# A change to a kernel

A Trainium2 kernel in Tile for eight cores. Each change is traced through the code before it is run; then its result is given, and at the end why.

## The inputs

From the reference program:

~~~python
D_MODEL = 1024
BATCH = 1
SEQ = 256
DEPTH = 2
N_META = 16
N_EVEN = (DEPTH + 1) // 2
N_ODD = DEPTH // 2
EPS = 1e-6
CONV_CH = D_MODEL // 2
CONV_WIDTH = 31
SB_HEADS = 8
SB_HEAD_DIM = 64
SB_WIDTH = SB_HEADS * SB_HEAD_DIM
Q_BLOCK = 128
EVEN_IN = 2 * CONV_CH + 3 * SB_WIDTH
EVEN_MIX = CONV_CH + SB_WIDTH
LRU_WIDTH = 1408
LRU_BLOCKS = 16
LRU_BLOCK_DIM = LRU_WIDTH // LRU_BLOCKS
LRU_CONV_WIDTH = 4
LRU_C = 8.0
D_FF = 2688
N_EXPERTS = 8
TOP_K = 2
D_FF_EXPERT = 3584
kernel_name = 'hybrid_conv_stickbreak_rglru_moe'
~~~

The reference program's inputs, by name, type and shape, before any split over the cores:

~~~text
x: bfloat16 [1, 256, 1024]
meta_tokens: bfloat16 [16, 1024]
mix_norm_even: bfloat16 [1, 1024]
w_in_even: bfloat16 [1, 1024, 2560]
conv_w: bfloat16 [1, 31, 512]
conv_b: bfloat16 [1, 512]
conv_ln_g: bfloat16 [1, 512]
conv_ln_b: bfloat16 [1, 512]
q_norm_g: bfloat16 [1, 64]
k_norm_g: bfloat16 [1, 64]
w_out_even: bfloat16 [1, 1024, 1024]
ffn_norm_even: bfloat16 [1, 1024]
ffn_w_gate: bfloat16 [1, 1024, 2688]
ffn_w_up: bfloat16 [1, 1024, 2688]
ffn_w_down: bfloat16 [1, 2688, 1024]
mix_norm_odd: bfloat16 [1, 1024]
w_in_odd: bfloat16 [1, 1024, 2816]
lru_conv_w: bfloat16 [1, 4, 1408]
lru_conv_b: bfloat16 [1, 1408]
gate_r_w: bfloat16 [1, 16, 88, 88]
gate_r_b: bfloat16 [1, 1408]
gate_i_w: bfloat16 [1, 16, 88, 88]
gate_i_b: bfloat16 [1, 1408]
lru_lambda: bfloat16 [1, 1408]
w_out_odd: bfloat16 [1, 1408, 1024]
ffn_norm_odd: bfloat16 [1, 1024]
router_w: bfloat16 [1, 1024, 8]
moe_w_gate: bfloat16 [1, 8, 1024, 3584]
moe_w_up: bfloat16 [1, 8, 1024, 3584]
moe_w_down: bfloat16 [1, 8, 3584, 1024]
~~~

## The kernel

This version passes the check below. Parts that the changes do not touch are left out, as marked.

~~~python
import numpy as np
import ml_dtypes
import concourse.bass as bass
from concourse import mybir
AF = mybir.ActivationFunctionType
ALU = mybir.AluOpType
BF = mybir.dt.bfloat16
F32 = mybir.dt.float32
I32 = mybir.dt.int32
U16 = mybir.dt.uint16
FH = mybir.dt.float16
EPS = 1e-6
GROUPS = [list(range(8))]
ALL = ("core_a", "core_b", "hbm")
PAIRS = ("core_a", "core_b")
LNEXP = "natural_log_exp_and_others"
T = 272
NT = 34
CAP = 256
NF = 14
TP = 36
TT = 8 * TP
# ... lines 23 to 36 left out
        "w_out_odd": (None, ALL, None),
        "moe_w_gate": (None, PAIRS, None, "hbm"),
        "moe_w_up": (None, PAIRS, None, "hbm"),
        "moe_w_down": (None, PAIRS, "hbm", None),
    }
def _constants():
    p = np.arange(128)[:, None]
    q = np.arange(128)[None]
    cols = {}
    cols["bd64"] = np.where(p // 64 == q // 64, 1.0 / 64, 0.0)
    c = np.arange(432)[None]
    base = np.where(c < 272, 0, np.where(c < 416, 272, 416))
    cols["mask"] = np.where(p >= c - base, -30000.0, 0.0)
    cols["nu"] = np.where(p >= q, -1.0, 0.0)
    cols["id2"] = (p % 64 == np.arange(64)[None]).astype(np.float32)
    cols["iota"] = np.broadcast_to(np.arange(1, CAP + 1)[None], (128, CAP)).astype(np.float32)
    j = np.arange(3)[None] * 12 + p % 12
    cols["valid"] = ((j < NT) & ~((p < 12) & (j < 16))).astype(np.float32)
    cols["us"] = (p < q).astype(np.float32)
    off, arrays, o = {}, [], 0
    for k, v in cols.items():
        off[k] = (o, v.shape[1])
        o += v.shape[1]
        arrays.append(v)
    return off, np.concatenate(arrays, axis=1).astype(ml_dtypes.bfloat16), np.eye(128).astype(ml_dtypes.bfloat16)
def kernel(tc, ins, outs):
    nc = tc.nc
    sy, ac, ve, po, pe = nc.sync, nc.scalar, nc.vector, nc.gpsimd, nc.tensor
    out = outs[0]
    pid = nc.partition_id()
    pair2 = pid // 2 * 2
    SYNC = mybir.DependencyInfo(mybir.DependencyClass.Sync, mybir.DependencyReason.DATA)
# ... lines 69 to 71 left out
    def after(late, early):
        tc.add_manual_dep(late.ins, early.ins.name, SYNC, reason="pace")
    with (
        tc.sbuf_pool(name="cst", bufs=1) as cst,
        tc.sbuf_pool(name="big", bufs=1) as big,
        tc.psum_pool(name="ps", bufs=7) as psp,
        tc.psum_pool(name="pw", bufs=1) as pswarm,
        tc.manual_schedule(),
    ):
        def bank(dt=F32):
            return psp.tile([128, 512 if dt == F32 else 1024], dt, name="bank")
        MU, MD, R0 = 57344, 2 * 57344, 3 * 57344
        LAY = {
            "wo": MD, "xt": MD + 16384, "win": MD + 22528, "xT": MD + 27648,
            "fg": MD + 32768, "fu": MD + 38144, "fd": MD + 43520, "wio": MD + 22528,
            "dl": MD + 55296, "woo": 49152, "junk2": 53248, "rbs": 106496, "agn": 107584, "gg": 106496, "tr": 108672, "ti": 110848,
            "htall": MD + 16384, "Pm": MD, "PG": MD + 4096,
            "send3a": MU, "send3b": MU + 2880, "rv4a": MU + 4608, "rv4b": MU + 7488, "otok0": MU + 9216, "otok1": MU + 10496,
            "of0": MU + 11264, "of1": MU + 11712, "ytm": MU + 20480, "otalla": MU + 28672, "otallb": MU + 40960,
        }
        def lay(base, *items):
            for nm, size in items:
                LAY[nm] = base
                base += (size + 31) // 32 * 32
            return base
        lay(R0, ("junk", 2048), ("sq", 544), ("rq", 1088), ("qh", 1088), ("zc", 1728), ("sp", 864), ("ww", 864),
            ("upad", 608), ("mix", 544), ("vtok", 384), ("dw", 2048), ("sg", 1088), ("selw", 1056), ("sel", 204), ("dge", 544), ("dgh", 544), ("dgl", 544),
            ("mixr", 544), ("xown", 1088))
        lay(R0, ("xc", 1088), ("lsq", 544), ("lrs", 136))
        for i in ("1", "2", "3"):
            LAY["hg" + i], LAY["sqn" + i] = 55296, 56384
        for i in ("1", "2"):
            lay(R0, ("hall" + i, 4352), ("send" + i, 4352))
        lay(R0 + 8704, ("hid", 1632), ("sl0", 1088), ("sl1", 1088), ("sl2", 1088), ("recv2", 4352))
        lay(R0 + 8704, ("xpad", 1100), ("xcv", 1088), ("aa", 2176), ("e2", 2176), ("yl", 1088), ("recv3", 4352))
        lay(R0, ("htok", 2080), ("xcmp0", 4096), ("xcmp1", 4096), ("GT", 2304), ("sm0", 1024), ("sm1", 1024), ("yT0", 1024),
            ("yT1", 1024), ("yT2", 1024), ("yT3", 1024), ("hidm0", 2048))
        class Arena:
            def tile(self, shape, dt, name):
                if name in LAY:
                    return big.tile(shape, dt, name=name, offset=LAY[name])
                return cst.tile(shape, dt, name=name)
        act = wts = Arena()
        ident = cst.tile([128, 128], BF, name="ident")
        C = cst.tile([128, carr.shape[1]], BF, name="C")
        xt = act.tile([128, 3, 1024], BF, name="xt")
        win = wts.tile([128, 8, 320], BF, name="win")
        vecA = cst.tile([32, 128], BF, name="vecA")
        vecB = cst.tile([64, 128], BF, name="vecB")
        vTG = cst.tile([128, 8], F32, name="vTG")
        vTA = cst.tile([128, 32], F32, name="vTA")
        vTB = cst.tile([128, 64], F32, name="vTB")
        rw = cst.tile([128, 8, 8], BF, name="rw")
        rwf = cst.tile([128, 8, 8], F32, name="rwf")
        def cc(name, rows=128, lo=0, n=None):
            o, w = off[name]
            return C[0:rows, o + lo:o + (w if n is None else lo + n)]
        def idt(rows=128, n=128):
            return ident[0:rows, 0:n]
        vecG = cst.tile([8, 128], BF, name="vecG")
        wrm = cst.tile([128, 512], BF, name="wrm")
        EPSB = cst.tile([128, 1], F32, name="EPSB")
# ... lines 134 to 138 left out
        sy.dma_start(out=xt[16:128, 0, :], in_=ins["x"][0, 0:112, :])
        sy.dma_start(out=ident[:], in_=itab[:, :])
        ac.dma_start(out=xt[0:16, 0, :], in_=ins["meta_tokens"][:, :])
        ac.dma_start(out=xt[0:16, 2, :], in_=ins["x"][0, 240:256, :])
        ac.preload_act_table_set(LNEXP)
        po.dma_start(out=vecG[:], in_=ins["mix_norm_even"][0].rearrange("(r c) -> r c", c=128))
        wi = ins["w_in_even"]
        def load_win(eng, slot, base):
            eng.dma_start(
                out=win[:, :, slot * 64:(slot + 1) * 64],
                in_=wi[0, :, bass.ds(pid * 64 + base, 64)].rearrange("(k p) c -> p k c", p=128),
            )
        load_win(sy, 0, 1024)
# ... lines 152 to 155 left out
        load_win(sy, 4, 2048)
        po.dma_start(out=vecA[0:15, :], in_=ins["conv_w"][0, 0:30, :].rearrange("(i j) c -> i (j c)", j=2))
        po.dma_start(out=vecA[15:16, 0:64], in_=ins["conv_w"][0, 30:31, :])
        po.dma_start(out=vecA[16:17, 0:64], in_=ins["conv_b"][:, :])
        po.dma_start(out=vecA[17:18, 0:64], in_=ins["q_norm_g"][:, :])
        po.dma_start(out=vecA[18:19, 0:64], in_=ins["k_norm_g"][:, :])
        T_ = {}
        mgt, mut, mdt = [None] * 8, [None] * 8, [None] * 14
        def gu_off(e, fc):
            return e * 28672 + fc * 8192
        def simple(nm, shape, view, src):
            def go():
                if nm not in T_:
                    T_[nm] = wts.tile(shape, BF, name=nm)
                return view(T_[nm]), src
            return go
        def gu(e, fc, kh, t):
            def go():
                lst, nm, o = ((mgt, "moe_w_gate", 0), (mut, "moe_w_up", MU))[t]
                n = 512 if fc < 3 else 256
                c = e * 4 + fc
                if lst[c] is None:
                    lst[c] = big.tile([128, 8, n], BF, name=f"{nm}{c}", offset=o + gu_off(e, fc))
                k0, k1 = (0, 8) if fc == 3 else (kh * 4, kh * 4 + 4)
                src = ins[nm][0, e, k0 * 128:k1 * 128, fc * 512:fc * 512 + n]
                return lst[c][:, k0:k1, :], src.rearrange("(k p) f -> p k f", p=128)
            return go
        DS = ((4, 5), (6, 7), (1, 2), (3, 0))
        def down(e, j):
            def go():
                mdt[j * 2 + e] = big.tile([128, NF, 256], BF, name=f"md{j}{e}", offset=MD + DS[j][e] * 7168)
                return mdt[j * 2 + e][:], ins["moe_w_down"][0, e, :, j * 256:(j + 1) * 256].rearrange("(f p) n -> p f n", p=128)
            return go
# ... lines 189 to 196 left out
        loads.append(simple("fd", [112, 3, 1024], lambda t: t[:], ins["ffn_w_down"][0].rearrange("(k p) n -> p k n", p=112)))
        for h, base in ((1, 1408 - 80), (0, 0)):
            loads.append(simple("wio", [128, 8, 512], lambda t, h=h: t[:, :, h * 256:(h + 1) * 256],
                                wid[0, :, bass.ds(pid * 176 + base, 256)].rearrange("(k p) c -> p k c", p=128)))
        loads.append(lambda: (rw[:], ins["router_w"][0].rearrange("(k p) e -> p k e", p=128)))
        def gu_all(e, fc):
            return [gu(e, fc, kh, t) for kh in range(2 if fc < 3 else 1) for t in range(2)]
# ... lines 204 to 213 left out
        load_at = [0]
        def prefetch(n, dep):
            for i in range(n):
                if load_at[0] < len(loads):
                    o, src = loads[load_at[0]]()
                    load_at[0] += 1
                    d = sy.dma_start(out=o, in_=src)
                    if i == 0 and dep is not None:
                        after(d, dep)
        prefetch(5, None)
        def load_vec(eng, r, nm, w_, n):
            eng.dma_start(out=vecB[r:r + n, 0:w_], in_=ins[nm][0].rearrange("(r c) -> r c", c=w_))
# ... lines 226 to 230 left out
        def exchange(dst, src, then=0, dep=None, **pattern):
            with tc.collective(replica_groups=GROUPS, sems=1, shared_outs=[dst]) as col:
                (recv,) = col.sems
                inc = col.remote_dma_broadcast_einops(dst, src, remote_sem=recv, **pattern)
                if then:
                    prefetch(then, dep or col.last_trigger)
                col.wait_inc(recv, inc, acquire=[dst])
        def rsqrt_small(dst, src_ps, tmp):
            ac.activation(tmp, src_ps, AF.Ln, bias=EPSB[0:tmp.shape[0], :])
            ac.activation(dst, tmp, AF.Exp, scale=-0.5)
        wps_ = pswarm.tile([128, 512], F32, name="wps_")
        ones = cst.tile([128, 128], BF, name="ones")
        cd = cst.tile([128, 128], BF, name="cd")
        c512 = cst.tile([64, 64], BF, name="c512")
        nones = cst.tile([128, 128], BF, name="nones")
        def warm(n):
            for _ in range(n):
                pe.matmul(wps_[:], wrm[:, 0:128], wrm[:], start=True, stop=True, skip_group_check=True)
        warm(8)
        ssq = act.tile([128, 3], F32, name="ssq")
        rst = act.tile([128, 3], F32, name="rst")
        junk = act.tile([128, 1024], BF, name="junk")
        junk2 = act.tile([128, 1024], BF, name="junk2")
        upad = act.tile([128, 304], FH, name="upad")
        vtok = act.tile([128, 3, 64], FH, name="vtok")
        ems = act.tile([128, 3], F32, name="ems")
        dge = act.tile([128, T], BF, name="dge")
        dgh = act.tile([128, T], BF, name="dgh")
        dgl = act.tile([128, T], BF, name="dgl")
        selw = act.tile([128, 528], BF, name="selw")
        sel = act.tile([128, 3, NT], BF, name="sel")
        ve.memset(ssq[:], 1.0)
        ve.memset(ones[:], 1.0)
        ve.memset(cd[:], 1.0 / 1024)
        ve.memset(c512[:], 1.0 / 512)
        ve.memset(nones[:], -1.0)
        ve.memset(upad[:], 0.0)
        ve.memset(vtok[:], 0.0)
        ve.memset(selw[:], 0.0)
        xT = act.tile([128, 8, T], FH, name="xT")
        ac.activation(junk[:], xt[:, 0, :], AF.Square, accum_out=ssq[:, 0:1])
        ve.scalar_tensor_tensor(out=junk2[:], in0=xt[:, 1, :], scalar=1.0, in1=xt[:, 1, :], op0=ALU.mult, op1=ALU.mult, accum_out=ssq[:, 1:2])
        ac.activation(junk[0:16, :], xt[0:16, 2, :], AF.Square, accum_out=ssq[0:16, 2:3])
        KG = ((0, 1, 2), (3, 4, 7), (5, 6))
        tbk = [bank(BF) for _ in KG]
        where = {k: tbk[g][:, i * T:(i + 1) * T] for g, ks in enumerate(KG) for i, k in enumerate(ks)}
        for k in range(8):
            pe.transpose(where[k][:, 256:272], xt[0:16, 2, k * 128:(k + 1) * 128], idt(16, 16))
        vb = bank(BF)
        pe.transpose(vb[:, 0:8], vecG[:, :], idt(8, 8))
        ve.tensor_copy(out=vTG[:], in_=vb[:, 0:8])
        for ks in KG:
            for k in ks:
                pe.transpose(where[k][:, 0:128], xt[:, 0, k * 128:(k + 1) * 128], idt())
                pe.transpose(where[k][:, 128:256], xt[:, 1, k * 128:(k + 1) * 128], idt())
        for k in range(8):
            if k in KG[1]:
                ac.activation(xT[:, k, :], where[k], AF.Copy, scale=vTG[:, k:k + 1])
            else:
                ve.tensor_scalar(out=xT[:, k, :], in0=where[k], scalar1=vTG[:, k:k + 1], scalar2=None, op0=ALU.mult)
        ve.tensor_scalar(out=ems[:], in0=ssq[:], scalar1=EPS / 1024, scalar2=EPS * EPS, op0=ALU.mult, op1=ALU.add)
        CH = ((0, 0, 128), (1, 128, 128), (2, 256, 16))
        for i, o, n in CH:
            ve.tensor_scalar(out=dge[:, o:o + n], in0=ident[:, 0:n], scalar1=ems[:, i:i + 1], scalar2=None, op0=ALU.mult)
        G1, G2 = bank(), bank()
        KO = (0, 1, 3, 2, 5, 4, 6, 7)
        for j, k in enumerate(KO):
            pe.matmul(G1[:, 0:T], win[:, k, 0:128], xT[:, k, :], start=j == 0, stop=j == 7)
        mq = bank()
        def g2(lo, hi):
            for j in range(lo, hi):
                pe.matmul(G2[:, 0:T], win[:, KO[j], 128:256], xT[:, KO[j], :], start=j == 0, stop=j == 7)
        g2(0, 4)
        va = bank(BF)
        pe.transpose(va[:, 0:32], vecA[:, :], idt(32, 32))
        ve.tensor_copy(out=vTA[:], in_=va[:, 0:32])
        pe.matmul(mq[:, 0:T], ones[:], dge[:], start=True, stop=False)
        ac.activation(rst[:], ssq[:], AF.Ln, scale=1.0 / 1024, bias=EPSB[:])
        ac.activation(rst[:], rst[:], AF.Exp, scale=-0.5)
        sq = act.tile([128, T], BF, name="sq")
        ac.activation(sq[:], G1[:, 0:T], AF.Square)
        pe.matmul(mq[:, 0:T], cc("bd64"), sq[:], start=False, stop=True)
        g2(4, 8)
        gq8 = cst.tile([64, 1], F32, name="gq8")
        ve.tensor_scalar(out=gq8[:], in0=vTA[0:64, 17:18], scalar1=vTA[0:64, 18:19], scalar2=0.125, op0=ALU.mult, op1=ALU.mult)
        for i, o, n in CH:
            ve.tensor_scalar(out=dgh[:, o:o + n], in0=ident[:, 0:n], scalar1=rst[:, i:i + 1], scalar2=None, op0=ALU.mult)
        for i, o, n in CH:
            ve.scalar_tensor_tensor(out=dgl[:, o:o + n], in0=ident[:, 0:n], scalar=rst[:, i:i + 1], in1=dgh[:, o:o + n], op0=ALU.mult, op1=ALU.subtract)
        zz = bank()
        W = 432
        pe.matmul(zz[:, 0:W], idt(), cc("mask"), start=True, stop=False, skip_group_check=True)
        rb = bank()
        pe.matmul(rb[:, 0:T], ones[:], dgh[:], start=True, stop=False)
        pe.matmul(rb[:, 0:T], ones[:], dgl[:], start=False, stop=True)
        vps = bank()
        for i, (o, n) in enumerate(((0, 128), (128, 128), (256, 16))):
            for k in range(8):
                pe.matmul(vps[0:n, i * 64:(i + 1) * 64], xT[:, k, o:o + n], win[:, k, 256:320], start=k == 0, stop=k == 7)
        rq = act.tile([128, T], F32, name="rq")
        ac.activation(rq[:], mq[:, 0:T], AF.Ln)
        ac.activation(rq[:], rq[:], AF.Exp, scale=-0.5)
        po.tensor_copy(out=selw[:, 256:384], in_=ident[:])
        for i in range(3):
            po.tensor_copy(out=sel[:, i, :], in_=selw[:, bass.ds(pid * NT + 256 - 128 * i, NT)])
        load_vec(po, 40, "lru_conv_b", 88, 2)
        load_vec(po, 42, "gate_r_b", 88, 2)
        load_vec(po, 44, "gate_i_b", 88, 2)
        load_vec(po, 46, "lru_lambda", 88, 2)
        po.dma_start(out=vecB[48:56, 0:88], in_=ins["lru_conv_w"][0].rearrange("j (b c) -> (j b) c", c=88))
        dw = wts.tile([128, 16, 64], BF, name="dw")
        po.tensor_tensor(out=dw[:], in0=cc("id2").unsqueeze(1).to_broadcast([128, 16, 64]),
                         in1=vTA[:, 0:16].unsqueeze(2).to_broadcast([128, 16, 64]), op=ALU.mult)
        rbs = act.tile([128, T], F32, name="rbs")
        agn = act.tile([128, T], F32, name="agn")
        ac.copy(rbs[:], rb[:, 0:T])
        qh = act.tile([64, 2, T], FH, name="qh")
        ve.scalar_tensor_tensor(out=qh[:, 0, :], in0=G1[0:64, 0:T], scalar=gq8[:], in1=rq[0:64, :], op0=ALU.mult, op1=ALU.mult)
        ve.tensor_tensor(out=qh[:, 1, :], in0=G1[64:128, 0:T], in1=rq[64:128, :], op=ALU.mult)
        sg = act.tile([64, T], F32, name="sg")
        ve.tensor_tensor(out=agn[:], in0=G2[:, 0:T], in1=rbs[:], op=ALU.mult)
        ve.tensor_scalar(out=sg[:], in0=agn[64:128, :], scalar1=-40.0, scalar2=None, op0=ALU.max)
        ac.activation(sg[:], sg[:], AF.Exp, scale=-1.0)
        pe.matmul(zz[:, 0:272], qh[:, 1, 0:128], qh[:, 0, :], start=False, stop=False, skip_group_check=True)
        pe.matmul(zz[:, 272:416], qh[:, 1, 128:256], qh[:, 0, 128:272], start=False, stop=False, skip_group_check=True)
        pe.matmul(zz[0:16, 416:432], qh[:, 1, 256:272], qh[:, 0, 256:272], start=False, stop=True, skip_group_check=True)
        zc = act.tile([128, W], F32, name="zc")
        sp = act.tile([128, W], FH, name="sp")
        ve.tensor_scalar(out=zc[:], in0=zz[:, 0:W], scalar1=40.0, scalar2=None, op0=ALU.min)
        ac.activation(zc[:], zc[:], AF.Exp)
        ac.activation(sg[:], sg[:], AF.Ln, bias=1.0)
# ... lines 362 to 366 left out
        for i, n in ((0, 128), (1, 128), (2, 16)):
            for m in range(8):
                pe.matmul(xo[:, m * NT:(m + 1) * NT], xt[0:n, i, m * 128:(m + 1) * 128], sel[0:n, i, :], start=i == 0 and m == 0,
                          stop=i == 2, skip_group_check=True)
        ve.scalar_tensor_tensor(out=sp[:], in0=zz[:, 0:W], scalar=60000.0, in1=zc[:], op0=ALU.min, op1=ALU.max)
        ve.tensor_tensor(out=upad[0:64, 30:30 + T], in0=agn[0:64, :], in1=sg[:], op=ALU.mult)
        po.tensor_tensor(out=upad[64:128, 29:29 + T], in0=agn[0:64, :], in1=sg[:], op=ALU.mult)
        ve.tensor_scalar(out=vtok[0:16, 2, :], in0=vps[0:16, 128:192], scalar1=rst[0:16, 2:3], scalar2=None, op0=ALU.mult)
        warm(4)
        cps = bank()
        def conv(lo, hi):
            for i in range(lo, hi):
                pe.matmul(cps[0:64, 0:T], dw[:, i, :], upad[:, 2 * i:2 * i + T], start=i == 0, stop=i == 15)
        pe.matmul(zz[:, 0:272], cc("nu"), sp[:, 0:272], start=False, stop=False, skip_group_check=True)
        pe.matmul(zz[:, 128:272], nones[:], sp[:, 272:416], start=False, stop=False, skip_group_check=True)
        pe.matmul(zz[:, 256:272], nones[:], sp[:, 416:432], start=False, stop=False, skip_group_check=True)
        pe.matmul(zz[:, 272:416], cc("nu"), sp[:, 272:416], start=False, stop=False, skip_group_check=True)
        pe.matmul(zz[:, 400:416], nones[:], sp[:, 416:432], start=False, stop=False, skip_group_check=True)
        pe.matmul(zz[:, 416:432], cc("nu"), sp[:, 416:432], start=False, stop=True, skip_group_check=True)
        conv(0, 6)
        ww = act.tile([128, W], FH, name="ww")
        ac.activation(ww[:], zz[:, 0:W], AF.Exp)
        mix = act.tile([128, T], FH, name="mix")
        ops = bank()
        pe.matmul(ops[64:128, 0:T], vtok[:, 0, :], ww[:, 0:272], start=True, stop=False, skip_group_check=True)
        pe.matmul(ops[64:128, 128:272], vtok[:, 1, :], ww[:, 272:416], start=False, stop=False, skip_group_check=True)
        pe.matmul(ops[64:128, 256:272], vtok[:, 2, :], ww[:, 416:432], start=False, stop=True, skip_group_check=True)
        conv(6, 16)
        ac.copy(mix[64:128, :], ops[64:128, 0:T])
        bmix = ve.tensor_scalar(out=mix[0:64, :], in0=cps[0:64, 0:T], scalar1=vTA[0:64, 16:17], scalar2=None, op0=ALU.add)
        mixr = act.tile([128, 8, NT], FH, name="mixr")
        exchange(mixr[:], mix[:].rearrange("p (s t) -> p s t", t=NT), then=2, dep=bmix, rearrange="R p S t -> S p R t")
        warm(4)
        lm = bank()
        for r in range(8):
            pe.matmul(lm[0:64, 0:NT], c512[:], mixr[0:64, r, :], start=r == 0, stop=r == 7)
        vb = bank(BF)
        pe.transpose(vb[:, 0:64], vecB[:, :], idt(64, 64))
        warm(2)
        xc = act.tile([64, 8, NT], F32, name="xc")
        ve.tensor_tensor(out=xc[:], in0=mixr[0:64, :, :], in1=lm[0:64, 0:NT].unsqueeze(1).to_broadcast([64, 8, NT]), op=ALU.subtract)
        ve.tensor_copy(out=vTB[:], in_=vb[:, 0:64])
        wo = T_["wo"]
        lsq = act.tile([64, 8, NT], BF, name="lsq")
        ac.activation(lsq[:], xc[:], AF.Square)
        lam = cst.tile([88, 8], F32, name="lam")
        hb = cst.tile([88, 4], F32, name="hb")
        ve.tensor_scalar(out=lam[:, 0:2], in0=vTB[0:88, 46:48], scalar1=-1.0, scalar2=None, op0=ALU.mult)
        ve.tensor_scalar(out=lam[:, 2:4], in0=lam[:, 0:2], scalar1=40.0, scalar2=None, op0=ALU.min)
# ... lines 416 to 418 left out
        for r in range(8):
            pe.matmul(lv[0:64, 0:NT], c512[:], lsq[:, r, :], start=r == 0, stop=r == 7)
        warm(6)
        ve.tensor_tensor(out=xc[:], in0=xc[:], in1=vTB[0:64, 24:32].unsqueeze(2).to_broadcast([64, 8, NT]), op=ALU.mult)
        lrs = act.tile([64, NT], F32, name="lrs")
        rsqrt_small(lrs[:], lv[0:64, 0:NT], lrs[:])
        ac.preload_act_table_set("silu_and_others")
        b1 = ve.tensor_tensor(out=xc[:], in0=xc[:], in1=lrs[:].unsqueeze(1).to_broadcast([64, 8, NT]), op=ALU.mult)
        ve.tensor_tensor(out=xc[:], in0=xc[:], in1=vTB[0:64, 32:40].unsqueeze(2).to_broadcast([64, 8, NT]), op=ALU.add)
        prefetch(2, b1)
        ac.activation(mixr[0:64, :, :], xc[:], AF.Silu)
        ac.preload_act_table_set(LNEXP)
        xown = act.tile([128, 8, NT], F32, name="xown")
        ve.tensor_copy(out=xown[:], in_=xo[:, 0:T].rearrange("p (m t) -> p m t", t=NT))
# ... lines 433 to 436 left out
        ve.tensor_tensor(out=lam[:, 2:4], in0=lam[:, 2:4], in1=lam[:, 0:2], op=ALU.max)
        ve.tensor_scalar(out=lam[:, 4:6], in0=lam[:, 2:4], scalar1=-4.0, scalar2=None, op0=ALU.mult)
        ve.tensor_scalar(out=lam[:, 6:8], in0=lam[:, 2:4], scalar1=-8.0, scalar2=None, op0=ALU.mult)
        ve.tensor_scalar(out=hb[:], in0=vTB[0:88, 42:46], scalar1=0.5, scalar2=None, op0=ALU.mult)
        h1 = act.tile([128, 8, NT], F32, name="h1")
        ve.tensor_tensor(out=h1[:], in0=wps[:, 0:T].rearrange("p (m t) -> p m t", t=NT), in1=xown[:], op=ALU.add)
        def norm_stats(h, name):
            sq = act.tile([128, 8, NT], BF, name="sqn" + name)
            ac.activation(sq[:], h[:], AF.Square)
            st = bank()
            for m in range(8):
                pe.matmul(st[:, 0:NT], cd[:], sq[:, m, :], start=m == 0, stop=m == 7)
            rs = act.tile([128, NT], F32, name="rs" + name)
            rsqrt_small(rs[:], st[:, 0:NT], rs[:])
            return rs
        last = [None]
        def norm(h, g0, name, dt=FH):
            hg = act.tile([128, 8, NT], F32, name="hg" + name)
            ve.tensor_tensor(out=hg[:], in0=h[:], in1=vTB[:, g0:g0 + 8].unsqueeze(2).to_broadcast([128, 8, NT]), op=ALU.mult)
            rs = norm_stats(h, name)
            hn = act.tile([128, 8, NT], dt, name="hn" + name)
            last[0] = ve.tensor_tensor(out=hn[:], in0=hg[:], in1=rs[:].unsqueeze(1).to_broadcast([128, 8, NT]), op=ALU.mult)
            return hn, hg, rs
        def gather_all(hn, name, then):
            hall = act.tile([128, 8, 8, NT], FH, name="hall" + name)
            exchange(hall[:].rearrange("p r m t -> p r (m t)"), hn[:].rearrange("p m t -> p (m t)"), then=then, dep=last[0], repeat="R p f -> S p R f")
            return hall
        def reduce_to_owner(send, h, name, then):
            recv = act.tile([128, 8, T], BF, name="recv" + name)
            exchange(recv[:], send[:].rearrange("p s m t -> p s (m t)"), then=then, dep=last[0], rearrange="R p S f -> S p R f")
            sm = bank()
            for r in range(8):
                pe.matmul(sm[:, 0:T], idt(), recv[:, r, :], start=r == 0, stop=r == 7)
            hn = act.tile([128, 8, NT], F32, name="h" + name)
            ins_ = ve.tensor_tensor(out=hn[:], in0=sm[:, 0:T].rearrange("p (m t) -> p m t", t=NT), in1=h[:], op=ALU.add)
            return hn, ins_
        warm(4)
        hn1 = norm(h1, 0, "1")[0]
        ac.preload_act_table_set("silu_and_others")
        hall1 = gather_all(hn1, "1", 3)
        warm(12)
        htall = act.tile([128, 3, 1024], BF, name="htall")
        Pm = act.tile([128, 2, 3, CAP], BF, name="Pm")
        dl = wts.tile([88, 8, 88], BF, name="dl")
        for i in range(8):
            po.tensor_scalar(out=dl[:, i, :], in0=idt(88, 88), scalar1=vTB[0:88, 48 + i:49 + i], scalar2=None, op0=ALU.mult)
        po.memset(htall[:], 0.0)
        po.memset(Pm[:], 0.0)
        fg, fu, fd = T_["fg"], T_["fu"], T_["fd"]
        hid = act.tile([112, 3, T], BF, name="hid")
        for f in range(3):
# ... lines 488 to 492 left out
            sl = act.tile([112, T], F32, name=f"sl{f}")
            b2 = ac.activation(sl[:], gp[0:112, 0:T], AF.Silu)
            if f == 0:
                prefetch(6, b2)
            ve.tensor_tensor(out=hid[:, f, :], in0=sl[:], in1=up[0:112, 0:T], op=ALU.mult)
        ac.preload_act_table_set(LNEXP)
        send1 = act.tile([128, 8, 8, NT], BF, name="send1")
        for m in range(8):
# ... lines 501 to 506 left out
            else:
                last[0] = ac.copy(send1[:, :, m, :], srcv)
        warm(9)
        h2, b3 = reduce_to_owner(send1, h1, "2", 2)
        prefetch(3, b3)
        hn2 = norm(h2, 8, "2")[0]
        ac.preload_act_table_set("exp_and_others")
        hall2 = gather_all(hn2, "2", 2)
        po.tensor_copy(out=rwf[:], in_=rw[:])
        warm(11)
        wio, woo, gr, gi = T_["wio"], T_["woo"], T_["gr"], T_["gi"]
        xpad = act.tile([88, 2, 3 + T], FH, name="xpad")
        po.memset(xpad[:], 0.0)
        def xproj(b):
            xp = bank()
            for k in range(8):
                pe.matmul(xp[0:88, 0:T], wio[:, k, 336 + b * 88:424 + b * 88], hall2[:, :, k, :], start=k == 0, stop=k == 7)
            b4 = ac.copy(xpad[:, b, 3:3 + T], xp[0:88, 0:T])
            if b == 0:
                prefetch(4, b4)
        xcv = act.tile([88, 2, T], FH, name="xcv")
        gg = act.tile([88, 2, T], F32, name="gg")
        tr = act.tile([88, 2, T], F32, name="tr")
        ti = act.tile([88, 2, T], F32, name="ti")
        aa = act.tile([88, 2, T], F32, name="aa")
        e2 = act.tile([88, 2, T], F32, name="e2")
        def conv4(b):
            cp = bank()
            for j in range(4):
                pe.matmul(cp[0:88, 0:T], dl[:, 2 * j + b, :], xpad[:, b, j:j + T], start=j == 0, stop=j == 3)
            ac.activation(xcv[:, b, :], cp[0:88, 0:T], AF.Identity, bias=vTB[0:88, 40 + b:41 + b])
        def gproj(b):
            g_ = bank()
            for k in range(8):
                pe.matmul(g_[0:88, 0:T], wio[:, k, b * 88:88 + b * 88], hall2[:, :, k, :], start=k == 0, stop=k == 7)
            return g_
        def gate(b, w_, t_, o):
            rp = bank()
            pe.matmul(rp[0:88, 0:T], w_[:, b, :], xcv[:, b, :], start=True, stop=True)
            return lambda: ac.activation(t_[:, b, :], rp[0:88, 0:T], AF.Tanh, scale=0.5, bias=hb[:, o + b:o + b + 1])
# ... lines 547 to 549 left out
        conv4(1)
        r0, i0, r1, i1 = gate(0, gr, tr, 0), gate(0, gi, ti, 2), gate(1, gr, tr, 0), gate(1, gi, ti, 2)
        g01 = [gproj(0), gproj(1)]
        r0()
# ... lines 554 to 559 left out
        for b in range(2):
            ve.tensor_tensor(out=e2[:, b, :], in0=aa[:, b, :], in1=aa[:, b, :], op=ALU.mult)
            ac.activation(e2[:, b, :], e2[:, b, :], AF.Sqrt, scale=-0.9999997, bias=1.0)
        ac.preload_act_table_set("gelu_apprx_tanh_and_others")
        for b in range(2):
            ac.activation(gg[:, b, :], g01[b][0:88, 0:T], AF.Gelu_apprx_tanh)
        ac.preload_act_table_set(LNEXP)
        for b in range(2):
            ve.scalar_tensor_tensor(out=ti[:, b, :], in0=ti[:, b, :], scalar=1.0, in1=xcv[:, b, :], op0=ALU.add, op1=ALU.mult)
        yl = act.tile([88, 2, T], BF, name="yl")
        send2 = act.tile([128, 8, 8, NT], BF, name="send2")
        dps = [bank() for _ in range(6)]
        warm(8)
        def scan(b):
            ve.tensor_tensor_scan(out=aa[:, b, :], data0=aa[:, b, :], data1=ti[:, b, :], initial=0.0, op0=ALU.mult, op1=ALU.add)
        ve.tensor_tensor(out=ti[:, 0, :], in0=ti[:, 0, :], in1=e2[:, 0, :], op=ALU.mult)
        scan(0)
        prefetch(2, ve.tensor_tensor(out=ti[:, 1, :], in0=ti[:, 1, :], in1=e2[:, 1, :], op=ALU.mult))
        ve.tensor_tensor(out=yl[:, 0, :], in0=aa[:, 0, :], in1=gg[:, 0, :], op=ALU.mult)
        scan(1)
        ve.tensor_tensor(out=yl[:, 1, :], in0=aa[:, 1, :], in1=gg[:, 1, :], op=ALU.mult)
        for m in range(6):
            pe.matmul(dps[m][:, 0:T], woo[:, 0, m * 128:(m + 1) * 128], yl[:, 0, :], start=True, stop=False)
        for m in range(8):
            if m < 6:
                dp = dps[m]
            else:
                dp = bank()
                pe.matmul(dp[:, 0:T], woo[:, 0, m * 128:(m + 1) * 128], yl[:, 0, :], start=True, stop=False)
            pe.matmul(dp[:, 0:T], woo[:, 1, m * 128:(m + 1) * 128], yl[:, 1, :], start=False, stop=True)
            srcv = dp[:, 0:T].rearrange("p (s t) -> p s t", t=NT)
            if m % 2 == 0:
                ve.tensor_scalar(out=send2[:, :, m, :], in0=srcv, scalar1=0.5, scalar2=None, op0=ALU.mult)
            else:
                last[0] = ac.activation(send2[:, :, m, :], srcv, AF.Copy, scale=0.5)
        warm(9)
        h3, b5 = reduce_to_owner(send2, h2, "3", 2)
        warm(2)
        htok = act.tile([TP, 1024], BF, name="htok")
        lgt = cst.tile([TP, 8], F32, name="lgt")
        lgall = cst.tile([96, 3, 8], F32, name="lgall")
        po.memset(htok[:], 0.0)
        po.memset(lgt[:], 0.0)
        hb3 = act.tile([128, 8, NT], BF, name="hb3")
        hg3 = act.tile([128, 8, NT], F32, name="hg3")
        sq3 = act.tile([128, 8, NT], BF, name="sqn3")
        g3 = vTB[:, 16:24].unsqueeze(2).to_broadcast([128, 8, NT])
        ve.tensor_tensor(out=hg3[:], in0=h3[:], in1=g3, op=ALU.mult)
        ac.activation(sq3[:], h3[:], AF.Square)
        ve.tensor_tensor(out=hb3[:], in0=h3[:], in1=g3, op=ALU.mult)
# ... lines 610 to 615 left out
        for m in range(8):
            pe.transpose(tbs[m // 4][0:NT, m % 4 * 128:(m % 4 + 1) * 128], hb3[:, m, :], idt())
        rs3 = act.tile([NT, 1], F32, name="rs3")
        rsqrt_small(rs3[:], st3[0:NT, 0:1], rs3[:])
        ve.tensor_scalar(out=lgt[0:NT, :], in0=lp[0:NT, 0:8], scalar1=rs3[:], scalar2=None, op0=ALU.mult)
        ac.activation(htok[0:NT, 0:512], tbs[0][0:NT, 0:512], AF.Copy, scale=rs3[:])
        ve.tensor_scalar(out=htok[0:NT, 512:1024], in0=tbs[1][0:NT, 0:512], scalar1=rs3[:], scalar2=None, op0=ALU.mult)
# ... lines 623 to 629 left out
        MB = [bank() for _ in range(4)]
        FB = [bank() for _ in range(2)]
        for b_ in MB:
            z_ = ac.copy(b_[:], wrm[:])
            if b_ is MB[0]:
                prefetch(len(loads) - load_at[0] - 3, z_)
        warm(6)
        NP = 96
        lgo = act.tile([NP, 2, 3], F32, name="lgo")
        l2 = act.tile([NP, 3, 8], F32, name="l2")
        m12 = act.tile([NP, 2, 3], F32, name="m12")
        dd = act.tile([NP, 3, 3], F32, name="dd")
        ge = act.tile([NP, 2, 3], F32, name="ge")
        mk_ = act.tile([NP, 2, 3], F32, name="mk_")
        mkb = act.tile([NP, 2, 3], BF, name="mkb")
        lgv = lgall[:]
        def over_e(ap, n=2):
            return ap.unsqueeze(1).to_broadcast([NP, n, 3])
        ve.tensor_reduce(out=m12[:, 0, :], in_=lgv, axis=mybir.AxisListType.X, op=ALU.max)
        ve.tensor_tensor(out=l2[:], in0=lgv, in1=m12[:, 0, :].unsqueeze(2).to_broadcast([NP, 3, 8]), op=ALU.is_ge)
        ve.tensor_copy(out=lgo[:].rearrange("p e s -> p s e"), in_=lgv[:, :, bass.ds(pair2, 2)])
        ve.scalar_tensor_tensor(out=l2[:], in0=l2[:], scalar=-1e30, in1=lgv, op0=ALU.mult, op1=ALU.add)
        ve.tensor_tensor(out=dd[:, 0:2, :], in0=lgo[:], in1=over_e(m12[:, 0, :]), op=ALU.subtract)
        ve.tensor_reduce(out=m12[:, 1, :], in_=l2[:], axis=mybir.AxisListType.X, op=ALU.max)
        ve.tensor_tensor(out=mk_[:], in0=lgo[:], in1=over_e(m12[:, 1, :]), op=ALU.is_ge)
        ve.tensor_tensor(out=mkb[:], in0=mk_[:], in1=over_e(cc("valid", NP)), op=ALU.mult)
        ve.tensor_tensor(out=dd[:, 2, :], in0=m12[:, 1, :], in1=m12[:, 0, :], op=ALU.subtract)
        ac.activation(dd[:], dd[:], AF.Exp)
        pt = bank()
        o1 = ones[0:NP, 0:NP]
        pe.matmul(pt[0:NP, 8:14], o1, mkb[:], start=True, stop=True, skip_group_check=True)
        pq = pt[0:NP, 0:6].rearrange("p (e s) -> p e s", s=3)
        pe.matmul(pq, cc("us", NP, 0, NP), mkb[:], start=False, stop=False, skip_group_check=True)
        pe.matmul(pq[:, :, 1:3], o1, mkb[:, :, 0:1].to_broadcast([NP, 2, 2]), start=False, stop=False, skip_group_check=True)
        pe.matmul(pq[:, :, 2:3], o1, mkb[:, :, 1:2], start=False, stop=True, skip_group_check=True)
        warm(3)
        cnt = act.tile([1, 4], F32, name="cnt")
        cni = act.tile([1, 4], I32, name="cni")
        ve.tensor_reduce(out=cnt[:, 0:2], in_=pt[0:1, 8:14].rearrange("p (e s) -> p e s", s=3), axis=mybir.AxisListType.X, op=ALU.add)
        ve.tensor_scalar(out=cni[:, 0:2], in0=cnt[:, 0:2], scalar1=2.0, scalar2=None, op0=ALU.max)
        pos = act.tile([NP, 2, 3], F32, name="pos")
        ve.scalar_tensor_tensor(out=pos[:], in0=pq, scalar=1.0, in1=mkb[:], op0=ALU.add, op1=ALU.mult)
        def one_hot(e):
            for g in range(3):
                ve.tensor_scalar(out=Pm[0:NP, e, g, :], in0=cc("iota", NP), scalar1=pos[:, e, g:g + 1], scalar2=None, op0=ALU.is_equal)
        one_hot(0)
        ve.tensor_scalar(out=cnt[:, 2:4], in0=cnt[:, 0:2], scalar1=128.0, scalar2=None, op0=ALU.is_gt)
        ve.tensor_scalar(out=cni[:, 2:4], in0=cnt[:, 2:4], scalar1=TT - 2.0, scalar2=2.0, op0=ALU.mult, op1=ALU.add)
        for b_ in FB:
            ac.copy(b_[:], wrm[:])
        shr = [pe.shape_register(i) for i in range(4)]
        def to_shapes(lo, hi, most):
            _, regs = nc.values_load_multi_w_load_instructions(
                cni[0:1, lo:hi], engines=[mybir.EngineType.PE], min_val=2, max_val=most,
                skip_runtime_bounds_check_because="counts of 256 tokens, raised to at least 2")
            for i, reg in zip(range(lo, hi), regs):
                pe.move_shape([shr[i]], [[(1, reg)]])
        to_shapes(0, 2, CAP)
        def dyn(ap, i):
            return ap.shape_from_register(shr[i])
        def either(m, out_, in_):
            if m % 2 == 0:
                return ac.copy(out_, in_)
            return ve.tensor_copy(out=out_, in_=in_)
        xcmp = [None, None]
        def gather(e):
            xcmp[e] = act.tile([128, 8, CAP], BF, name=f"xcmp{e}")
            for m in range(4):
                for g in range(3):
                    for h in range(2):
                        c_ = (2 * m + h) * 128
                        pe.matmul(dyn(MB[m][:, h * CAP:(h + 1) * CAP], e), htall[:, g, c_:c_ + 128], dyn(Pm[:, e, g, :], e),
                                  start=g == 0 and h == 0, stop=g == 2, skip_group_check=True)
            for m in range(4):
                src = MB[m][:].rearrange("p (m n) -> p m n", n=CAP)
                either(m, xcmp[e][:, m * 2:m * 2 + 2, :], src)
        gather(0)
        ac.preload_act_table_set("silu_and_others")
        one_hot(1)
        ve.tensor_scalar(out=dd[:, 2, :], in0=dd[:, 2, :], scalar1=1.0, scalar2=None, op0=ALU.add)
        ve.reciprocal(dd[:, 2, :], dd[:, 2, :])
        ve.tensor_tensor(out=ge[:], in0=dd[:, 0:2, :], in1=over_e(dd[:, 2, :]), op=ALU.mult)
        to_shapes(2, 4, TT)
        hidm = [None] * 8
        PG = None
        GT = None
        def hid(F):
            e, f = divmod(F, NF)
            return hidm[e * 4 + f // 4][:, f % 4, :]
        for F in range(2 * NF):
            e, f = divmod(F, NF)
            c = e * 4 + f // 4
            if F == 2:
                gather(1)
                prefetch(2, None)
            if F == 0:
                PG = act.tile([NP, 2, 3, CAP], BF, name="PG")
                for e_ in range(2):
                    for g in range(3):
                        po.tensor_scalar(out=PG[:, e_, g, :], in0=Pm[0:NP, e_, g, :], scalar1=ge[:, e_, g:g + 1], scalar2=None, op0=ALU.mult)
            if F in (11, 13):
                if F == 11:
                    GT = act.tile([128, 2, 2, TT], BF, name="GT")
                e_ = (F - 11) // 2
                gb = bank(BF)
                for h in range(2):
                    for g in range(3):
                        o = h * TT + g * NP
                        pe.transpose(gb[:, o:o + NP], PG[:, e_, g, h * 128:(h + 1) * 128], idt(NP, NP))
                ac.copy(GT[:, e_, :, :], gb[:, 0:2 * TT].rearrange("p (h t) -> p h t", t=TT))
                if F == 13:
                    prefetch(100, None)
            fb = FB[F % 2] if F < 4 else (FB + MB)[F % 6]
            gp, up = fb[:, 0:CAP], fb[:, CAP:2 * CAP]
            if f % 4 == 0:
                o = LAY["hidm0"] if c == 0 else gu_off((c - 1) // 4, (c - 1) % 4)
                hidm[c] = big.tile([128, 4, CAP], BF, name=f"hidm{c}", offset=o)
            fs = slice(f % 4 * 128, (f % 4 + 1) * 128)
            for k in range(8):
                pe.matmul(dyn(gp, e), mgt[c][:, k, fs], dyn(xcmp[e][:, k, :], e), start=k == 0, stop=k == 7, skip_group_check=True)
            for k in range(8):
                pe.matmul(dyn(up, e), mut[c][:, k, fs], dyn(xcmp[e][:, k, :], e), start=False, stop=k == 7, skip_group_check=True)
            sl = act.tile([128, CAP], F32, name=f"sm{F % 2}")
            ac.activation(sl[:], gp, AF.Silu)
            ve.tensor_tensor(out=hid(F), in0=sl[:], in1=up, op=ALU.mult)
        NM = (5, 3)
        M0 = (0, 5)
        send3 = [act.tile([128, 8, NM[h], TP], BF, name="send3" + "ab"[h]) for h in range(2)]
        rv4 = [act.tile([128, 8, NM[h] * TP], BF, name="rv4" + "ab"[h]) for h in range(2)]
        ytm = act.tile([128, 4, 1024], BF, name="ytm")
        yTs = [None] * 8
        def take(m):
            if m < 7:
                yTs[m] = act.tile([128, 2 * CAP], BF, name=f"yT{m % 4}")
                either(m, yTs[m][:], bank_of(m)[:])
        def scatter(m):
            yb = bank(BF)
            for i in range(4):
                pe.transpose(yb[:, i * 128:(i + 1) * 128], yTs[m][:, i * 128:(i + 1) * 128], idt())
            for k, w_ in ((0, 4),) if m < 7 else ((0, 2), (2, 2)):
                either(m + 1 + k // 2, ytm[:, k:k + w_, m * 128:(m + 1) * 128],
                       yb[:, k * 128:(k + w_) * 128].rearrange("p (i d) -> p i d", d=128))
        def combine(m):
            op = bank()
            ms = slice(m * 128, (m + 1) * 128)
            pe.matmul(op[:, 0:TT], ytm[:, 0, ms], GT[:, 0, 0, :], start=True, stop=False)
            pe.matmul(op[:, 0:TT], ytm[:, 2, ms], GT[:, 1, 0, :], start=False, stop=False)
            for e in range(2):
# ... lines 778 to 786 left out
        otall = [act.tile([NT, 8, NM[h] * 128], BF, name="otall" + "ab"[h]) for h in range(2)]
        otok = [None, None]
        def own_add(h):
            n = NM[h] * TP
            sm = bank()
            for r in range(8):
                pe.matmul(sm[:, 0:n], idt(), rv4[h][:, r, :], start=r == 0, stop=r == 7)
            return sm
        def own_out(h, sm):
            n = NM[h] * TP
            of = act.tile([128, NM[h], NT], BF, name=f"of{h}")
            ve.tensor_tensor(out=of[:], in0=sm[:, 0:n].rearrange("p (m t) -> p m t", t=TP)[:, :, 0:NT],
                             in1=h3[:, M0[h]:M0[h] + NM[h], :], op=ALU.add)
            tb = bank(BF)
            for m in range(NM[h]):
                pe.transpose(tb[0:NT, m * 128:(m + 1) * 128], of[:, m, :], idt())
            otok[h] = act.tile([NT, NM[h] * 128], BF, name=f"otok{h}")
            hw_ = NM[h] // 2 * 128
            ac.copy(otok[h][:, 0:hw_], tb[0:NT, 0:hw_])
            ve.tensor_copy(out=otok[h][:, hw_:NM[h] * 128], in_=tb[0:NT, hw_:NM[h] * 128])
        def bank_of(m, e=0):
            return MB[2] if (m, e) == (7, 1) else MB[(m + 2) % 4]
        def down_mm(m, F):
            e, f = divmod(F, NF)
            w_ = mdt[m // 2 * 2 + e][:, f, m % 2 * 128:(m % 2 + 1) * 128]
            pe.matmul(dyn(bank_of(m, e)[:, e * CAP:(e + 1) * CAP], e), w_, dyn(hid(F), e), start=F == 0 or (m == 7 and f == 0),
                      stop=f == NF - 1, skip_group_check=True)
# ... lines 814 to 821 left out
        yTs[7] = act.tile([128, 2 * CAP], BF, name="yT3")
# ... lines 823 to 840 left out
            def send(h):
                i4[h] = col.remote_dma_broadcast_einops(rv4[h][:], send3[h][:].rearrange("p s m t -> p s (m t)"), remote_sem=q4[h],
                                                        rearrange="R p S f -> S p R f")
            def give(h):
                io[h] = col.remote_dma_broadcast_einops(otall[h][:], otok[h][:], remote_sem=qo[h], repeat="R p f -> S p R f")
# ... lines 846 to 861 left out
~~~

## The check

Each version is built for the chip and then run in the instruction-level simulator with its race detector on. The run must end, and the outputs must be finite and agree with the reference within bounds. A version can fail by a data race, a semaphore race, a deadlock, NaN or inf, wrong values, a read of memory that it has not written, or a refusal by the build. The simulator fills memory that was never written with NaN and refuses most reads of bytes that still belong to an earlier tile. Tile gives a tile its slot at its first write; tiles of one tag take their slots in the order in which the code first writes them, while other ready work may be reordered; a deadlock over slots is found when the kernel is built.

## Change 1, to the kernel above

~~~diff
--- before.py
+++ after.py
@@ -43,16 +43,11 @@
     p = np.arange(128)[:, None]
     q = np.arange(128)[None]
     cols = {}
-    cols["bd64"] = np.where(p // 64 == q // 64, 1.0 / 64, 0.0)
-    c = np.arange(432)[None]
-    base = np.where(c < 272, 0, np.where(c < 416, 272, 416))
-    cols["mask"] = np.where(p >= c - base, -30000.0, 0.0)
     cols["nu"] = np.where(p >= q, -1.0, 0.0)
     cols["id2"] = (p % 64 == np.arange(64)[None]).astype(np.float32)
     cols["iota"] = np.broadcast_to(np.arange(1, CAP + 1)[None], (128, CAP)).astype(np.float32)
     j = np.arange(3)[None] * 12 + p % 12
     cols["valid"] = ((j < NT) & ~((p < 12) & (j < 16))).astype(np.float32)
-    cols["us"] = (p < q).astype(np.float32)
     off, arrays, o = {}, [], 0
     for k, v in cols.items():
         off[k] = (o, v.shape[1])
@@ -97,7 +92,7 @@
         lay(R0, ("junk", 2048), ("sq", 544), ("rq", 1088), ("qh", 1088), ("zc", 1728), ("sp", 864), ("ww", 864),
             ("upad", 608), ("mix", 544), ("vtok", 384), ("dw", 2048), ("sg", 1088), ("selw", 1056), ("sel", 204), ("dge", 544), ("dgh", 544), ("dgl", 544),
             ("mixr", 544), ("xown", 1088))
-        lay(R0, ("xc", 1088), ("lsq", 544), ("lrs", 136))
+        lay(R0 + 11808, ("xc", 1088), ("lsq", 544), ("lrs", 136))
         for i in ("1", "2", "3"):
             LAY["hg" + i], LAY["sqn" + i] = 55296, 56384
         for i in ("1", "2"):
@@ -240,6 +235,9 @@
             ac.activation(dst, tmp, AF.Exp, scale=-0.5)
         wps_ = pswarm.tile([128, 512], F32, name="wps_")
         ones = cst.tile([128, 128], BF, name="ones")
+        bd64 = cst.tile([128, 128], BF, name="bd64")
+        far = cst.tile([128, 128], BF, name="far")
+        us = cst.tile([128, 128], BF, name="us")
         cd = cst.tile([128, 128], BF, name="cd")
         c512 = cst.tile([64, 64], BF, name="c512")
         nones = cst.tile([128, 128], BF, name="nones")
@@ -261,6 +259,9 @@
         sel = act.tile([128, 3, NT], BF, name="sel")
         ve.memset(ssq[:], 1.0)
         ve.memset(ones[:], 1.0)
+        ve.memset(bd64[:], 0.0)
+        ve.memset(bd64[0:64, 0:64], 1.0 / 64)
+        ve.memset(bd64[64:128, 64:128], 1.0 / 64)
         ve.memset(cd[:], 1.0 / 1024)
         ve.memset(c512[:], 1.0 / 512)
         ve.memset(nones[:], -1.0)
@@ -309,7 +310,7 @@
         ac.activation(rst[:], rst[:], AF.Exp, scale=-0.5)
         sq = act.tile([128, T], BF, name="sq")
         ac.activation(sq[:], G1[:, 0:T], AF.Square)
-        pe.matmul(mq[:, 0:T], cc("bd64"), sq[:], start=False, stop=True)
+        pe.matmul(mq[:, 0:T], bd64[:], sq[:], start=False, stop=True)
         g2(4, 8)
         gq8 = cst.tile([64, 1], F32, name="gq8")
         ve.tensor_scalar(out=gq8[:], in0=vTA[0:64, 17:18], scalar1=vTA[0:64, 18:19], scalar2=0.125, op0=ALU.mult, op1=ALU.mult)
@@ -319,7 +320,8 @@
             ve.scalar_tensor_tensor(out=dgl[:, o:o + n], in0=ident[:, 0:n], scalar=rst[:, i:i + 1], in1=dgh[:, o:o + n], op0=ALU.mult, op1=ALU.subtract)
         zz = bank()
         W = 432
-        pe.matmul(zz[:, 0:W], idt(), cc("mask"), start=True, stop=False, skip_group_check=True)
+        for k, (o, n) in enumerate(((0, 128), (272, 128), (416, 16))):
+            pe.matmul(zz[:, o:o + n], far[:], cc("nu", 128, 0, n), start=k == 0, stop=False, skip_group_check=True)
         rb = bank()
         pe.matmul(rb[:, 0:T], ones[:], dgh[:], start=True, stop=False)
         pe.matmul(rb[:, 0:T], ones[:], dgl[:], start=False, stop=True)
@@ -330,6 +332,7 @@
         rq = act.tile([128, T], F32, name="rq")
         ac.activation(rq[:], mq[:, 0:T], AF.Ln)
         ac.activation(rq[:], rq[:], AF.Exp, scale=-0.5)
+        po.tensor_scalar(out=far[:], in0=ident[:], scalar1=30000.0, scalar2=None, op0=ALU.mult)
         po.tensor_copy(out=selw[:, 256:384], in_=ident[:])
         for i in range(3):
             po.tensor_copy(out=sel[:, i, :], in_=selw[:, bass.ds(pid * NT + 256 - 128 * i, NT)])
@@ -475,6 +478,7 @@
         ac.preload_act_table_set("silu_and_others")
         hall1 = gather_all(hn1, "1", 3)
         warm(12)
+        po.tensor_scalar(out=us[:], in0=cc("nu"), scalar1=1.0, scalar2=None, op0=ALU.add)
         htall = act.tile([128, 3, 1024], BF, name="htall")
         Pm = act.tile([128, 2, 3, CAP], BF, name="Pm")
         dl = wts.tile([88, 8, 88], BF, name="dl")
@@ -513,7 +517,7 @@
         ac.preload_act_table_set("exp_and_others")
         hall2 = gather_all(hn2, "2", 2)
         po.tensor_copy(out=rwf[:], in_=rw[:])
-        warm(11)
+        warm(8)
         wio, woo, gr, gi = T_["wio"], T_["woo"], T_["gr"], T_["gi"]
         xpad = act.tile([88, 2, 3 + T], FH, name="xpad")
         po.memset(xpad[:], 0.0)
@@ -523,7 +527,7 @@
                 pe.matmul(xp[0:88, 0:T], wio[:, k, 336 + b * 88:424 + b * 88], hall2[:, :, k, :], start=k == 0, stop=k == 7)
             b4 = ac.copy(xpad[:, b, 3:3 + T], xp[0:88, 0:T])
             if b == 0:
-                prefetch(4, b4)
+                prefetch(7, b4)
         xcv = act.tile([88, 2, T], FH, name="xcv")
         gg = act.tile([88, 2, T], F32, name="gg")
         tr = act.tile([88, 2, T], F32, name="tr")
@@ -574,7 +578,7 @@
             ve.tensor_tensor_scan(out=aa[:, b, :], data0=aa[:, b, :], data1=ti[:, b, :], initial=0.0, op0=ALU.mult, op1=ALU.add)
         ve.tensor_tensor(out=ti[:, 0, :], in0=ti[:, 0, :], in1=e2[:, 0, :], op=ALU.mult)
         scan(0)
-        prefetch(2, ve.tensor_tensor(out=ti[:, 1, :], in0=ti[:, 1, :], in1=e2[:, 1, :], op=ALU.mult))
+        ve.tensor_tensor(out=ti[:, 1, :], in0=ti[:, 1, :], in1=e2[:, 1, :], op=ALU.mult)
         ve.tensor_tensor(out=yl[:, 0, :], in0=aa[:, 0, :], in1=gg[:, 0, :], op=ALU.mult)
         scan(1)
         ve.tensor_tensor(out=yl[:, 1, :], in0=aa[:, 1, :], in1=gg[:, 1, :], op=ALU.mult)
@@ -592,8 +596,9 @@
                 ve.tensor_scalar(out=send2[:, :, m, :], in0=srcv, scalar1=0.5, scalar2=None, op0=ALU.mult)
             else:
                 last[0] = ac.activation(send2[:, :, m, :], srcv, AF.Copy, scale=0.5)
-        warm(9)
+        warm(6)
         h3, b5 = reduce_to_owner(send2, h2, "3", 2)
+        prefetch(1, b5)
         warm(2)
         htok = act.tile([TP, 1024], BF, name="htok")
         lgt = cst.tile([TP, 8], F32, name="lgt")
@@ -659,7 +664,7 @@
         o1 = ones[0:NP, 0:NP]
         pe.matmul(pt[0:NP, 8:14], o1, mkb[:], start=True, stop=True, skip_group_check=True)
         pq = pt[0:NP, 0:6].rearrange("p (e s) -> p e s", s=3)
-        pe.matmul(pq, cc("us", NP, 0, NP), mkb[:], start=False, stop=False, skip_group_check=True)
+        pe.matmul(pq, us[0:NP, 0:NP], mkb[:], start=False, stop=False, skip_group_check=True)
         pe.matmul(pq[:, :, 1:3], o1, mkb[:, :, 0:1].to_broadcast([NP, 2, 2]), start=False, stop=False, skip_group_check=True)
         pe.matmul(pq[:, :, 2:3], o1, mkb[:, :, 1:2], start=False, stop=True, skip_group_check=True)
         warm(3)
~~~

### Trace

1. Hunks in order.
   - `_constants`: columns `bd64`, `mask` and `us` go; `off` and the array width shrink together.
   - `lay(R0 + 11808, ...)`: moves `xc`, `lsq`, `lrs`.
   - New `cst` tiles `bd64`, `far`, `us`, each [128,128] BF.
   - Three memsets on `bd64`.
   - `mq` matmul takes `bd64[:]`.
   - Mask matmul on `zz` becomes three matmuls with stationary `far`.
   - `po.tensor_scalar(out=far[:], ...)` added after the `rq` activations.
   - `po.tensor_scalar(out=us[:], ...)` added after `hall1`.
   - `warm(11)` to 8; `prefetch(4, b4)` to 7; `prefetch(2, ...)` at the scan removed; `warm(9)` to 6; `prefetch(1, b5)` added.
   - `pq` matmul takes `us[0:NP, 0:NP]`.

2. Constants. Is a removed column still read? The printed readers were `cc("bd64")`, `cc("mask")` and `cc("us", ...)`, and all three are replaced. `off` and `arrays` are filled in one loop, so the offsets of `nu`, `id2`, `iota` and `valid` follow the narrower array, and `C` is sized from `carr.shape[1]`. The lines that load `C` are left out.

3. Offsets of `xc`. The R0 list adds up in bytes as: junk 2048, sq 2592, rq 3680, qh 4768, zc 6496, sp 7360, ww 8224, upad 8832, mix 9376, vtok 9760, dw 11808, sg 12896, selw 13952, sel 14176 (each an end). So `xc` lies at 11808 to 12896, exactly on `sg`; `lsq` at 12896 to 13440 and `lrs` from 13440 to 13576, both inside `selw`. Is either old tile still needed? The last readers of `sg` are the two `upad` multiplies, before `mix` and the exchange. The last reader of `selw` is the `sel` copy loop. `sel` itself begins at 13952 and is untouched. `mixr`, which `xc` is computed from, lies at 15808 to 16352, clear of all three. Tile orders the overlap from its access history, and every old access precedes the new one in the code. No fault here.

4. `bd64`. Memset to 0, then [0:64, 0:64] and [64:128, 64:128] to 1/64: the old block pattern, exact in bf16. Starts at partitions 0 and 64 are ordinary. The three writes are on VectorE and precede the reader in the code, and the overlapping writes are tracked by Tile. The value and the order both hold.

5. The mask product. With `far` = 30000·I, `far.T @ nu` gives −30000 where p >= q, in whatever bf16 rounding 30000 takes, the same as the old mask entry. The old mask over columns 0:272 was nonzero only for c < 128, since p never reaches 128; over 272:416 only for 272 to 399; over 416:432 in all 16 columns for p >= q. The three new windows, 0:128, 272:400 and 416:432, match.

6. The uncovered columns 128:272 and 400:416 of `zz`: are they stale? `start=k == 0` on the first matmul clears the written bits of the whole 2 KiB bank across the quadrants written; the Trainium skill's PSUM page says a matmul without that flag overwrites where the bit is clear. `pe.matmul(zz[:, 0:272], qh...)` then adds on 0:128 and overwrites 128:272; `zz[:, 272:416]` adds on 272:400 and overwrites 400:416. The second and third mask matmuls land on clear bits and overwrite. The 16-partition matmul at 416:432 adds to columns already written on all 128 partitions. The accumulation is right provided `far` holds its value.

7. Who writes `far` before that? The readers are
   `pe.matmul(zz[:, o:o + n], far[:], cc("nu", 128, 0, n), start=k == 0, ...)`,
   placed directly after `W = 432`. The only writer in print is
   `po.tensor_scalar(out=far[:], in0=ident[:], scalar1=30000.0, ...)`.
   That stands after `rb`, after the whole `vps` loop and after both `rq` activations, so later in the code than the reads. Between `far = cst.tile(...)` and the matmuls every line is printed (the next gap is lines 362 to 366, further down), so no hidden line writes it: the memsets cover `ssq`, `ones`, `bd64`, `cd`, `c512`, `nones`, `upad`, `vtok`, `selw`, and never `far`.

8. Could scheduling still put the GpSimd write first? Dependencies are recorded in the order in which the code issues the accesses. Here the read comes first, so the pair is recorded as write-after-read: the write has to wait for the PE, not the PE for the write. No reordering can legally turn it round, and `tc.manual_schedule()` adds nothing that would. Trip k=0: PE loads `far` as stationary operand, 128 x 128 bf16, from bytes no instruction has written. Trips k=1 and k=2 do the same. `far` is in `cst` with `bufs=1` under its own name, so there is no earlier generation of the tile to supply the value.

9. What follows: the simulator has NaN in those bytes, so the first matmul reads unwritten memory. Had it gone on, the sum over 128 rows would spread NaN into `zz`, then through `ww` and `mix` to every core. The read is the earlier event.

10. `us` = nu + 1: 0 where p >= q and 1 elsewhere, the old `us`. It is written on GpSimd after `hall1`, long before the `pq` matmul, and [0:96, 0:96] is inside it. The same question that catches `far` is answered here by the code order.

11. Prefetch counts: 4 + 2 becomes 7 + 1, two more loads before the `MB` fill, which takes `len(loads) - load_at[0] - 3` and so absorbs them. Whether three more loads issued at `xproj(0)` land on bytes such as `woo` (49152) or `gg` (106496) that are still to be used depends on the load order, lines 204 to 213, left out. This stays open. Fewer `warm` matmuls change only the scratch bank `wps_`.

12. Weighing: the read of `far` before its only write is certain on every schedule and comes early, in the attention part. The prefetch shift is only possible and comes later. A refusal of the unwritten tile while building is a lesser chance, as is NaN being the reported form. Forecast: the run stops on a read of never-written memory at the mask matmul.

Verdict before the run: it reads memory that it has not written, or goes out of bounds (chance of passing: 3 in 100).

### Result

The version read memory that it had not written, or went out of bounds.

~~~text
concourse.bass_interp.WorkerFailure: Worker process crashed during simulation: 1 (exit code 1), 2 (exit code 1), 3 (exit code 1), 4 (exit code 1), 5 (exit code 1), 6 (exit code 1), 7 (exit code 1), 8 (exit code 1)
Worker 1 raised RuntimeError: Attempt to read data for sbuf tensor far_166 (id: 24) accessed memory that's uninitialized
(The other workers' errors are in this exception's `raised`, and on stderr.)
~~~

## Trying a fix

Step 7 of the trace found this fault. `far_166` is the tile `far`, read by the three mask matmuls into `zz` ahead of its only write, `po.tensor_scalar(out=far[:], ...)`. The repair has to put that write before `for k, (o, n)`; `ident` is already in use there. `bd64` and `us` are written before their readers.

~~~diff
--- before.py
+++ after.py
@@ -319,4 +319,5 @@
         for i, o, n in CH:
             ve.scalar_tensor_tensor(out=dgl[:, o:o + n], in0=ident[:, 0:n], scalar=rst[:, i:i + 1], in1=dgh[:, o:o + n], op0=ALU.mult, op1=ALU.subtract)
+        po.tensor_scalar(out=far[:], in0=ident[:], scalar1=30000.0, scalar2=None, op0=ALU.mult)
         zz = bank()
         W = 432
@@ -333,5 +334,4 @@
         ac.activation(rq[:], mq[:, 0:T], AF.Ln)
         ac.activation(rq[:], rq[:], AF.Exp, scale=-0.5)
-        po.tensor_scalar(out=far[:], in0=ident[:], scalar1=30000.0, scalar2=None, op0=ALU.mult)
         po.tensor_copy(out=selw[:, 256:384], in_=ident[:])
         for i in range(3):
~~~

The write of `far` now precedes its reads, so the matmuls wait for it and receive 30000 on the diagonal. No space or semaphore count changes. Whether the seven loads at `xproj(0)` reach bytes of `woo`, `gg` or `tr` before their use depends on a partly left-out order. By count the extra loads likely stop just short of those bytes, so a pass is expected. Chance of passing: 86 in 100.

The patched version passed the check.

The run confirms that the mask matmuls now read a written `far`; the patched version was not run on a chip. The patch cures the fault and gives up no part of the change. The write could also stand right after `far = cst.tile(...)`. The forecast's "likely stop just short of those bytes" guesses at left-out load lines. The pass shows that the prefetch counts are accepted, not where those loads land.

## Why change 1 failed

The rule that decides is that Tile takes the direction of a dependency from the order in which the code issues the accesses, so a write placed after a read waits for that read. The refusal of never-written memory comes from the check.

Before the change the mask product took `idt()` and `cc("mask")`, slices of `ident` and `C`. `ident` is filled by a printed DMA near the top, and `C` likely by one in the left-out lines; neither waited on a GpSimd instruction placed further down.

A chip would be harmed too by the failing code order: the stationary operand would be whatever SBUF held, so the scores lose their mask or gain arbitrary terms (not run).

The trace in hindsight. Steps 7 and 8 decided it, and both hold.

Recounted: the R0 offsets (`sg` 11808 to 12896, `selw` to 13952, `mixr` 15808 to 16352), the mask windows 0:128, 272:400 and 416:432, and the prefetch totals 4 + 2 against 7 + 1. All agree.

Step 11 left the load order open because its lines are not printed. The patched version keeps the same prefetch counts, so the check accepts them. The moved `xc`, the `bd64` blocks, the three-part mask and `us` are likewise unchanged in the patched version.

To carry over. When a constant that arrived by DMA is replaced by a tile computed on the chip, find its writer and check that it stands before the first read in code order, since Tile takes the direction of the dependency from that order.
